# A change to a kernel

A Trainium2 kernel in raw Bass. Each change is traced through the code before it is run; then its result is given, and at the end why.

## The inputs

From the reference program:

~~~python
D_MODEL = 1024
BATCH = 1
SEQ = 256
DEPTH = 2
GRID_W = 64
N_Q_HEADS = 8
N_KV_HEADS = 2
HEAD_DIM = 64
Q_BLOCK = 128
ROPE_THETA = 10000.0
ATTN_WIDTH = N_Q_HEADS * HEAD_DIM
KV_WIDTH = N_KV_HEADS * HEAD_DIM
SGU_GROUPS = 8
SGU_WIDTH = 512
SGU_GROUP_DIM = SGU_WIDTH // SGU_GROUPS
SGU_CHUNK = 128
Q_END = ATTN_WIDTH
K_END = Q_END + KV_WIDTH
V_END = K_END + KV_WIDTH
Z_END = V_END + 2 * SGU_WIDTH
GA_END = Z_END + D_MODEL
IN_COLS = GA_END + D_MODEL
N_EXPERTS = 64
TOP_K = 8
N_GROUPS = 8
TOPK_GROUPS = 4
EXPERT_FF = 256
SHARED_FF = 256
ROUTED_SCALE = 2.5
MOE_BLOCK = 128
ALPHA = (2 * DEPTH) ** 0.25
BETA = (8 * DEPTH) ** -0.25
CTX_LEN = 256
N_MIXERS = 2
N_ATT = (DEPTH + 1) // 2
N_RWKV = DEPTH // 2
ATT_Q_HEADS = D_MODEL // HEAD_DIM
ATT_KV_HEADS = ATT_Q_HEADS // 4
ATT_GROUP = ATT_Q_HEADS // ATT_KV_HEADS
WINDOW = 128
BLOCK = 128
ROPE_BASE = 10000.0
RWKV_HEADS = D_MODEL // HEAD_DIM
DECAY_LORA = 64
ICLR_LORA = 64
GATE_LORA = 128
D_FF = 4 * D_MODEL
def setup_inputs(seed=0):
    out = dict(first_inputs(seed))
    for name, value in second_inputs(seed + 1).items():
        if name != "x":
            out[name + "_2"] = value
    return out
def setup_inputs(seed=0):
    import zlib
    import numpy as np
    out = dict(_drawn_inputs(seed))
    spreads = {}
    factors = {'q_scale': 8.0,
     'k_scale': 8.0,
     'sgu_ln_g': 8.0,
     'sgu_ln_b': 8.0,
     'b_spatial': 8.0,
     'w_branch_a': 2.785,
     'att_q_gain_2': 8.0,
     'att_k_gain_2': 8.0,
     'att_sink_2': 8.0,
     'rwkv_w1_2': 5.009,
     'rwkv_w2_2': 4.826,
     'rwkv_gn_g_2': 2.769,
     'rwkv_gn_b_2': 28.036}
    for name, (base, spread) in spreads.items():
        noise = np.random.default_rng([zlib.crc32(name.encode()), seed]).standard_normal(out[name].shape)
        drawn = base * np.exp(spread * noise) if base else spread * noise
        out[name] = jnp.asarray(drawn.astype(out[name].dtype))
    for name, factor in factors.items():
        out[name] = (out[name] * factor).astype(out[name].dtype)
    return out
~~~

## The kernel

This version passes the check below. Parts that the changes do not touch are left out, as marked.

~~~python
import math
from itertools import chain, groupby
from contextlib import ExitStack
import numpy as np
import concourse.bass as bass
from concourse import mybir
from concourse.alu_op_type import AluOpType as ALU
ACT = mybir.ActivationFunctionType
F32 = mybir.dt.float32
F32R = mybir.dt.float32r
AX = mybir.AxisListType.X
ALPHA = 4.0 ** 0.25
# ... lines 13 to 21 left out
NQ = NR // 2
# ... lines 23 to 45 left out
        self.sem, self.at, self.n = sem, at, 0
    def __call__(self, key=None, by=1):
# ... lines 48 to 57 left out
        self.tiles, self.of = tiles, {}
        self.restart()
    def restart(self):
        self.freed, self.turn, self.among = [() for _ in self.tiles], 0, range(8)
    def take(self, key, *freed):
        i = self.among[self.turn % len(self.among)]
        self.turn += 1
        return self.hold(i, key, *freed)
    def hold(self, i, key, *freed):
        old, self.freed[i], self.of[key] = self.freed[i], freed, self.tiles[i]
        return self.tiles[i], old
class Slots:
    def __init__(self, tiles, places, landed):
        self.places, self.tiles, self.landed, self.of, self.at = places, tiles, landed, {}, {}
        self.restart()
    def restart(self):
        self.used, self.turn, self.size = [() for _ in self.tiles], 0, NRING
    def take(self, key, used):
        i = self.turn % self.size
        self.turn = i + 1
        old, self.used[i], self.of[key], self.at[key] = self.used[i], used, self.tiles[i], self.places[i]
        return i, self.tiles[i], old
# ... lines 80 to 91 left out
    def act(self, out, in_, func, key=None, bias=0.0, scale=1.0, accum=None):
        more = {} if accum is None else {"accum_out": accum}
        self.e.wait_ge(*self.done.now())
        self.e.activation(out, in_, func, bias=bias, scale=scale, **more).then_inc(*self.done(key))
    def cp(self, out, in_, key=None):
        self.act(out, in_, ACT.Copy, key)
    def fma(self, out, in_, scale, bias, key=None):
        self.act(out, in_, ACT.Identity, key, bias=bias, scale=scale)
# ... lines 100 to 102 left out
    def tt(self, out, a, b, op, key=None):
        self.e.wait_ge(*self.done.now())
        self.e.tensor_tensor(out, a, b, op).then_inc(*self.done(key))
    def stt(self, out, a, s, b, op0, op1, key=None):
        self.e.wait_ge(*self.done.now())
        self.e.scalar_tensor_tensor(out, a, s, b, op0, op1).then_inc(*self.done(key))
    def ts(self, out, a, s1, s2, op0, op1, key=None):
# ... lines 110 to 112 left out
    def fma(self, out, in_, scale, bias, key=None):
        self.ts(out, in_, scale, bias, ALU.mult, ALU.add, key)
    def red(self, out, a, op, key=None):
        self.e.wait_ge(*self.done.now())
        self.e.tensor_reduce(out, a, AX, op).then_inc(*self.done(key))
    def rcp(self, out, a, key=None):
        self.e.wait_ge(*self.done.now())
        self.e.reciprocal(out, a).then_inc(*self.done(key))
    def cp(self, out, a, key=None):
        self.e.wait_ge(*self.done.now())
        self.e.tensor_copy(out, a).then_inc(*self.done(key))
    def ms(self, out, value, key=None):
        self.e.wait_ge(*self.done.now())
        self.e.memset(out, value).then_inc(*self.done(key))
    def top8(self, out, a, key=None):
        self.e.wait_ge(*self.done.now())
        self.e.max(out, a).then_inc(*self.done(key))
    def drop8(self, out, vals, a, imm, key=None):
        self.e.wait_ge(*self.done.now())
        self.e.match_replace(out, vals, a, imm).then_inc(*self.done(key))
    def bns(self, out, a, key=None):
        self.e.wait_ge(*self.done.now())
        self.e.bn_stats(out, a).then_inc(*self.done(key))
    def bna(self, out, a, key=None):
        self.e.wait_ge(*self.done.now())
        self.e.bn_aggr(out, a).then_inc(*self.done(key))
    def scan(self, out, a, b, key=None):
        self.e.wait_ge(*self.done.now())
        self.e.tensor_tensor_scan(out, a, b, 0.0, ALU.mult, ALU.add).then_inc(*self.done(key))
def bc(a, dim, n):
    dims = [list(d) for d in a.ap]
    dims.insert(dim, [0, n])
    return bass.AP(a.tensor, a.offset, dims)
# ... lines 146 to 148 left out
    ins = None
    for i, (a, b) in enumerate(pairs):
        ins = pe.matmul(out, a, b, start=start and i == 0, stop=stop and i == len(pairs) - 1)
    return ins
def program(nc, D, out):
    ctx = ExitStack()
    with ctx:
        def sb(name, n):
            return ctx.enter_context(nc.sbuf_tensor(name, [128, n], F32))
        at = Values()
# ... lines 159 to 165 left out
        XS = sb("XS", 2048)
        ident = sb("ident", 128)
        ones = sb("ones", 128)
        eps5 = sb("eps5", 1)
        eps6 = sb("eps6", 1)
# ... lines 171 to 182 left out
        psum = Banks([ctx.enter_context(nc.psum_tensor(f"ps{i}", [128, 512], F32)) for i in range(8)])
# ... lines 184 to 187 left out
        made = signal("pe_made")
# ... lines 189 to 198 left out
        VO = D["voff"]
        rw, rb, ltri, tri = (routing[:, i:j] for i, j in ((0, 512), (512, 576), (576, 640), (640, 832)))
        gate = [gates[:, 0:1024], gates[:, 1024:2048]]
        cr = condr[:, :].rearrange("p (k c) -> p k c", k=8)
        mv2 = mod2[:, :].rearrange("p (l v k s) -> p l v k s", l=2, v=6, k=8)
        XC = gates
        X = [XS[:, :].rearrange("p (k t) -> p k t", k=8), XC[:, :].rearrange("p (k t) -> p k t", k=8)]
# ... lines 206 to 209 left out
        def vec(name, n=8):
            o = VO[name]
            return vecs[:, o:o + n]
        def keep_warm(pe, b, n):
            for _ in range(n):
                pe.matmul(b[:, 0:256], ident[:, :], condr[:, 0:256], start=True, stop=True)
# ... lines 216 to 222 left out
        def load(sp, key, used, src, parts=None, also=()):
            i, tile, old = weights.take(key, [used, *also])
            for use in old:
                sp.wait_ge(*at[use])
            if i >= NRING + NAPART and weights.fresh is not None:
                ended(sp, weights.fresh, "pe", "act", "dve")
                weights.fresh = None
            dst = tile[:, 0:src.shape[1]] if parts is None else tile.rearrange("p (a b) -> p a b", a=parts)
            sp.dma_start(dst, src).then_inc(*weights.landed[i](key, 16))
        def freed(pe, old):
            for key in old:
                reach(pe, *at[key])
        def reach(pe, sem, n):
            if reached.get(sem, 0) < n:
                pe.wait_ge(sem, n)
                reached[sem] = n
        VECTORS = [(0, v) for v in range(6)] + [(1, v) for v in range(6)]
        FROM = (2, 8, 12)
# ... lines 241 to 981 left out
        ACC = 4
# ... lines 983 to 1002 left out
        def rounds(l):
            for p in range(-1, NR):
                Q = (p + 3) // 2 if p % 2 else (p + 2) // 2
# ... lines 1006 to 1012 left out
        def expert_rows(eng, name, l, e, first=FIRST):
# ... lines 1014 to 1037 left out
        def moe_pe(pe, l):
# ... lines 1039 to 1121 left out
            for p, new, Q, ks in rounds(l):
# ... lines 1123 to 1159 left out
                if p < 0:
                    places()
                    for i in range(4):
                        _, old = psum.hold(ACC + i, ("sum", l, i), ("sum out", l, i))
# ... lines 1164 to 1178 left out
                def block():
                    for e in range(64):
                        for t in range(2):
                            _, old = psum.hold((p % 2, 2)[t], ("over gu", l, e, t), ("over h", l, e, t))
# ... lines 1183 to 1210 left out
                if new == SHARE:
                    _, old = psum.hold(p % 2, ("shared up", l), ("shared h", l, 1))
# ... lines 1213 to 1308 left out
        def moe_dve(dve, l):
# ... lines 1310 to 1319 left out
            both = E.HX[:, 512:768].rearrange("p (g r c) -> p g r c", g=16, r=2)
            sums = E.HX[:, 0:512].rearrange("p (g d c) -> p g d c", g=16, d=4)
# ... lines 1322 to 1401 left out
            for p, new, Q, ks in rounds(l):
# ... lines 1403 to 1436 left out
                if new == SHARE:
                    dve.wait_ge(*at["shared a", l])
                    dve.wait_ge(*at["shared up", l])
# ... lines 1440 to 1443 left out
                    dve.wait_ge(*at["shared turned", l])
# ... lines 1445 to 1450 left out
            for nh in range(2):
                dve.wait_ge(*at["added", l, NR - 1, nh])
# ... lines 1453 to 1456 left out
            for t in range(2):
# ... lines 1458 to 1461 left out
                dve.wait_ge(*at["ln root", ("moe", l), t])
# ... lines 1463 to 1466 left out
        def norm_pe(pe, key, s, sq, *waits):
# ... lines 1468 to 1470 left out
            group(pe, b[:, 0:256], [(ones[:, :], sq[:, k, :]) for k in range(8)]).then_inc(*made((key, "squares", s)))
        def norm_act(act, do, key, l, which, s, sq, R, AB, dst_of, *waits):
# ... lines 1473 to 1478 left out
        def norm_root(act, do, key, s, R):
            act.wait_ge(*at[key, "squares", s])
            do.act(R, psum.of[key, "squares", s][:, 0:256], ACT.Sqrt, (key, "root", s), bias=eps6[:, 0:1],
                   scale=1.0 / 1024)
        def norm_scale(act, do, key, l, which, s, sq, AB, dst_of):
            ab = AB[:, s * 8:s * 8 + 8]
            act.wait_ge(*at[key, "scaled", s])
# ... lines 1486 to 1490 left out
        def norm_factor(dve, do, key, l, which, s, R, AB):
            ab = AB[:, s * 8:s * 8 + 8]
            do.stt(ab, mv2[:, l, 3 * which + 1, :, s], 1.0, vec(f"n{which + 1}g{l}"), ALU.add, ALU.mult)
            dve.wait_ge(*at[key, "root", s])
# ... lines 1495 to 1500 left out
        def eighths_act(act, do, key, l, which, streams, m, added):
            for k in range(8):
                act.wait_ge(*at[*added, k])
                if k == 0:
                    do.act(m.Rs[streams[0]][:, 0:1], eps6[:, 0:1], ACT.Sqrt)
                for s in streams:
                    do.act(m.sq[s][:, k, :], X[s][:, k, :], ACT.Square, (key, "squared", s, k))
            for s in streams:
                norm_root(act, do, key, s, m.Rs[s])
            for k in range(1, 8, 2):
                for s in streams:
                    act.wait_ge(*at[key, "scaled", s, k // 2])
                    do.fma(m.dst_of(s, k), m.sq[s][:, k, :], m.AB[:, s * 8 + k:s * 8 + k + 1],
                           mv2[:, l, 3 * which, k, s:s + 1], (key, "normed", s, k))
        def eighths_pe(pe, key, streams, m):
            banks = []
            for s in streams:
                b, old = psum.take((key, "squares", s), (key, "root", s))
                freed(pe, old)
                banks.append(b)
            for k in range(8):
                for s, b in zip(streams, banks):
                    reach(pe, *at[key, "squared", s, k])
                    ins = pe.matmul(b[:, 0:256], ones[:, :], m.sq[s][:, k, :], start=k == 0, stop=k == 7)
                    if k == 7:
                        ins.then_inc(*made((key, "squares", s)))
        def eighths_dve(dve, do, key, l, which, streams, m):
            for s in streams:
                norm_factor(dve, do, key, l, which, s, m.Rs[s], m.AB)
            for q in range(4):
                f = slice(2 * q, 2 * q + 2)
                for s in streams:
                    do.tt(m.sq[s][:, f, :], X[s][:, f, :], bc(m.Rs[s], 1, 2), ALU.mult, (key, "scaled", s, q))
                for s in streams:
                    k = 2 * q
                    do.fma(m.dst_of(s, k), m.sq[s][:, k, :], m.AB[:, s * 8 + k:s * 8 + k + 1],
                           mv2[:, l, 3 * which, k, s:s + 1], (key, "normed", s, k))
        def normed(eng, key, s):
            eng.wait_ge(*at[key, "normed", s, 6])
            eng.wait_ge(*at[key, "normed", s, 7])
# ... lines 1541 to 1547 left out
        PRODUCTS = (1, 2, 6, 7, 5, 3, 4)
        FREES = {1: "t1", 2: "c11", 3: "c12", 4: "c21", 5: "c22", 6: "u2", 7: "u3"}
        PAIRS = [[(s, j) for s in streams for j in range(16)] for streams in ((1, 0), (0,))]
        class MlpMemory:
            def __init__(self, nseg):
                self.n = nseg * 128
                if nseg == 2:
                    x, ring, tokens, ab, left, temps, ctx_, rs, raw1 = (
# ... lines 1556 to 1559 left out
                else:
                    tokens, sq, rs, ab, x, ring, left, temps, rows, spread, diag = (
# ... lines 1562 to 1580 left out
            def dst_of(self, s, k):
                j, e = k // 2, k % 2
                part = self.raw[j // self.per][:, e, :, j % self.per, :]
# ... lines 1584 to 1591 left out
            def half(self, kk, h):
                return self.h1[h][:, kk, :] if self.n == 256 else self.h1[0][:, kk, h * 128:h * 128 + 128]
        MLP = [MlpMemory(2), MlpMemory(1)]
# ... lines 1595 to 1599 left out
        def mlp_sp(sp, pump, l):
# ... lines 1601 to 1606 left out
            for m, (s, j) in enumerate(PAIRS[l]):
                load(sp, ("mlp2", l, m), out_done(l, m), D["mlp2"][l, j])
                if s:
                    later_sp(sp, 16 + m)
        def hidden_left(l, i, p, j):
            k = weights.of["mlp1", l, i].rearrange("p (j e c n) -> p j e c n", j=4, e=2, c=2)
# ... lines 1613 to 1626 stand in the diff
                    reach(pe, *at["sums", l, i, p])
# ... lines 1628 to 1635 stand in the diff
            s, j = PAIRS[l][n]
            m, w = MLP[l], weights.of["mlp2", l, n].rearrange("p (e h c) -> p e h c", e=2, h=2)
            h, ring = m.h1[s], m.ring[n % 2]
            left = [v[:, j % 2 * 128:j % 2 * 128 + 128] for v in m.left[n // 2 % 2]]
            t0, t1 = slice(0, 128), slice(128, 256)
            operands = {1: (h[:, 2 * j, t0], w[:, 0, 0, :]), 2: (h[:, 2 * j + 1, t0], w[:, 1, 0, :]), 3: (left[2], w[:, 1, 1, :]),
# ... lines 1642 to 1645 left out
            for p, seat in zip(PRODUCTS, seats):
                if j == 0:
                    _, old = psum.hold(seat, ("p", l, "out", s, p), (FREES[p], l, "out", s))
# ... lines 1649 to 1670 left out
        def rows_pe(pe, n):
# ... lines 1672 to 1674 left out
            for i in range(4):
# ... lines 1676 to 1679 left out
                else:
                    t, h = divmod(n - 2, 2)
                    ins = pe.transpose(b[:, o], X[0][:, 4 * h + i, t * 128:t * 128 + 128], ident[:, :])
            ins.then_inc(*made(("rows", n)))
        def mlp_pe(pe, pump, l, nseg):
# ... lines 1685 to 1693 stand in the diff
            psum.among = ((psum.turn + 7) % 8,)
            for n, (s, j) in enumerate(PAIRS[l]):
# ... lines 1696 to 1699 left out
                if l == 0 and n == 21:
                    eighths_pe(pe, ("scan", 1), [1], R)
                if l and 1 <= n < 7:
                    rows_pe(pe, n - 1)
                out_pe(pe, l, n, seats)
            psum.turn, psum.among = psum.among[0], range(8)
# ... lines 1706 to 1712 stand in the diff
                    h = h[:, 2 * i:2 * i + 2, :]
                    do.act(h, h, ACT.Relu)
                    do.act(h, h, ACT.Square, ("squared", l, i) if k == nseg - 1 else None)
            def first_term(key, t1):
# ... lines 1717 to 1737 left out
        def combined_dve(dve, do, key, t1, u, c11, c12, c21, c22):
# ... lines 1739 to 1742 left out
            dve.wait_ge(*at["t1", *key])
# ... lines 1744 to 1762 left out
        def mlp_pool(pool, l, before):
            do = VectorSteps(pool, filled)
            pool.wait_ge(*at[*before])
            for i in range(16):
                sums_pool(pool, do, l, i)
        def right_dve(dve, do, l, n):
            w = weights.of["mlp2", l, n].rearrange("p (e h c) -> p e h c", e=2, h=2)
            t1, t2, t4 = MLP[l].ring[n % 2]
# ... lines 1771 to 1776 left out
        def left_dve(dve, do, l, q):
# ... lines 1778 to 1780 left out
            dve.wait_ge(*at["squared", l, j + 1])
# ... lines 1782 to 1787 left out
        def tokens_dve(dve, do, l, nseg):
            m = MLP[l]
            for s in range(nseg):
                dve.wait_ge(*at[("mlp", l), "normed", s, 7])
            parts = [(r, *(t[q] for t in m.tokens)) for q, r in enumerate(m.raw)]
            for r, t1, t2, t4 in parts:
                do.tt(t1, r[:, 0, 1], r[:, 0, 0], ALU.subtract)
            for r, t1, t2, t4 in parts:
                do.tt(t2, r[:, 1, 1], t1, ALU.subtract, ("tokens", l, 6) if r is m.raw[-1] else None)
            for r, t1, t2, t4 in parts:
                do.tt(r[:, 0, 1], r[:, 1, 1], r[:, 0, 1], ALU.subtract, ("tokens", l, 7) if r is m.raw[-1] else None)
            for r, t1, t2, t4 in parts:
                do.tt(t4, t2, r[:, 1, 0], ALU.subtract, ("tokens", l, 4) if r is m.raw[-1] else None)
            if at.counting:
                at.known["tokens", l, 5] = at["tokens", l, 6]
        def back_dve(dve, do, s, q):
            dve.wait_ge(*at["back", s, q])
            for kk in range(2):
                k = 2 * q + kk
                x = X[s][:, k, :]
                do.stt(x, psum.of["back", s, q][:, kk * 256:kk * 256 + 256], mv2[:, 0, 5, k, s:s + 1], x, ALU.mult, ALU.add,
                       ("mlp added", 0, s, k))
        def mlp_dve(dve, pump, l, nseg, before):
            do, m, pairs = VectorSteps(dve, formed), MLP[l], PAIRS[l]
# ... lines 1812 to 1819 stand in the diff
                    right_dve(dve, do, l, i - 14)
                if i == 14:
# ... lines 1822 to 1871 left out
        class AttentionMemory:
            def first(self, h):
# ... lines 1874 to 1926 left out
        def turning_pe(pe, s, src, warm=0):
# ... lines 1928 to 1940 left out
        def attention_pe(pe, pump):
# ... lines 1942 to 1949 left out
            ins.then_inc(*made(("qkv", "squares", 1)))
# ... lines 1951 to 2001 left out
        def attention_act(act):
# ... lines 2003 to 2009 left out
            for k in range(1, 8, 2):
                act.wait_ge(*at["qkv", "scaled", 1, k // 2])
# ... lines 2012 to 2017 left out
            for i, t in BLOCKS:
# ... lines 2019 to 2023 left out
                if i != 5:
                    act.wait_ge(*at["head sums", i, t])
# ... lines 2026 to 2032 left out
        def attention_dve(dve, pump):
# ... lines 2034 to 2055 left out
            for i, t in BLOCKS:
# ... lines 2057 to 2060 left out
                dve.wait_ge(*at["qkv squares", i, t])
# ... lines 2062 to 2070 left out
                dve.wait_ge(*at["head root", i, t])
# ... lines 2072 to 2079 left out
            def context_added(i, x):
                if (i, x) in OUT_AT:
# ... lines 2082 to 2084 left out
                    do.stt(x, psum.of["attended", mt, 1][:, 0:256], mv2[:, 0, 2, mt, 1:2], x, ALU.mult, ALU.add,
                           ("attention added", mt, "context"))
            attend_dve(dve, pump, b_heads(), context_added)
            for mt in range(8):
                dve.wait_ge(*at["attended", mt, 0])
                add_gated(do, 0, 0, mt, psum.of["attended", mt, 0], 1, ("attention added", mt))
# ... lines 2091 to 2096 stand in the diff
                    0, *[2048] * 7, 512, 512, 1088, 128, 8)
                self.base = 7 * 2048 + 1024 + 1088 + 128 + 8
                self.r, self.k, self.kk, self.b = (v8(a) for a in (r, k_, kk, b_))
# ... lines 2100 to 2125 left out
            def read(self, r, ks):
                d, t0, t1 = READS[r]
                return self.Y[d][:, ks, t0:t1]
# ... lines 2129 to 2132 left out
        R = ScanMemory()
# ... lines 2134 to 2150 left out
        SB = [ScanBuffers(d) for d in range(2)]
# ... lines 2152 to 2203 left out
        def features_pe(pe, s):
# ... lines 2205 to 2241 left out
            ins.then_inc(*made(("kk sums", s)))
# ... lines 2243 to 2245 left out
            if s == 0:
                for d in range(2):
# ... lines 2248 to 2252 left out
                    group(pe, b[:, 0:256], [(w[:, k, :], R.xg[:, k, :]) for k in range(8)]).then_inc(*made(("gate low", d)))
                for d in range(2):
# ... lines 2255 to 2257 left out
                    for q in range(4):
# ... lines 2259 to 2264 left out
                        ins.then_inc(*made(("gate up", d, q)))
# ... lines 2266 to 2268 left out
        def spread_pe(pe, key, rows, ready, warm=0):
            for j in range(4):
                _, old = psum.take((key, "spread", j), (key, "spread out", j))
# ... lines 2272 to 2280 left out
        def spread_dve(dve, do, key, dst, done=None):
# ... lines 2282 to 2327 left out
        def decays_act(act, s, d, j, c):
            do, m, sums = ScalarSteps(act, acted), SB[d], R.sg[d][:, :, c * 64:c * 64 + 64]
# ... lines 2330 to 2356 left out
        def mix(do, s, m, dst, ks=range(8)):
# ... lines 2358 to 2420 left out
        def in_turn(s, first, second, beside=()):
# ... lines 2422 to 2435 left out
        def steps(s, d):
            order = list(chunks(d))
# ... lines 2438 to 2447 left out
        def seat(a, o):
# ... lines 2449 to 2453 left out
        def scan_pe(pe, s, d):
# ... lines 2455 to 2490 left out
            def read(y, G, away):
                for a, o in each_head():
                    k, i = seat(a, o)
                    r = other(k) if away else k
                    yield pe.matmul(y[a // 4][o, a % 4, :], m.VU[a // 4][r, i, :], G[r, i, 1, :],
                                    start=not away and a % 4 == 0, stop=away and a % 4 == 3)
# ... lines 2497 to 2506 left out
            def to_state(dz):
                for a, o in each_head():
                    _, i = seat(a, o)
# ... lines 2510 to 2633 left out
        def scan_act(act, s, d):
# ... lines 2635 to 2642 left out
            def shifted_bonus(q):
                act.wait_ge(*at["bonus", "out", q])
                for k in (2 * q, 2 * q + 1):
                    do.act(R.bonus[:, k, :], R.bonus[:, k, :], ACT.Identity, ("bonus shifted", q) if k % 2 else None,
                           bias=vec("gn_b")[:, k:k + 1])
            for j, c, _, after in steps(s, d):
# ... lines 2649 to 2659 left out
                for lev in range(1, 5):
                    if (s, d, j) == (0, 0, 2):
                        act.wait_ge(*at["rk", lev])
                        for k in (2 * lev - 2, 2 * lev - 1):
                            do.act(R.bonus[:, k, :], R.bonus[:, k, :], ACT.Copy, ("bonus part", lev) if k % 2 else None,
                                   scale=vec("r_k")[:, k:k + 1])
# ... lines 2666 to 2699 left out
        def scan_dve(dve, s, d):
# ... lines 2701 to 2703 left out
            def from_the_end(c):
                sums = R.sg[d][:, :, c * 64:c * 64 + 64]
                do.tt(m.Ep[:, :, 1:65], bc(sums[:, :, 63], 2, 64), sums, ALU.subtract)
                do.cp(m.Ep[:, :, 0], sums[:, :, 63], ("from the end", s, d, c))
            def scaled(j, c):
# ... lines 2709 to 2720 left out
            for j, c, z, after in steps(s, d):
# ... lines 2722 to 2752 left out
                for lev in range(1, 5):
# ... lines 2754 to 2758 left out
                    if (s, d, j) == (0, 0, 3):
                        q = lev - 1
                        dve.wait_ge(*at["wide out", 0, 2, 3])
                        dve.wait_ge(*at["bonus", q])
# ... lines 2763 to 2784 left out
        def scan_pool(pool, s, d):
            do, m = VectorSteps(pool, filled), SB[d]
            def grown(j, c):
# ... lines 2788 to 2790 left out
                elif d == 0 and s == 0:
                    pool.wait_ge(*at["gate low", 1])
# ... lines 2793 to 2798 left out
            for j, c, z, after in steps(s, d):
# ... lines 2800 to 2810 left out
                for lev in range(1, 5):
# ... lines 2812 to 2816 left out
                    if (s, d, j) == (0, 0, 1):
                        pool.wait_ge(*at["gate low", 1])
                        do.tt(R.bonus[:, 2 * lev - 2:2 * lev, :], R.rec[:, 2 * lev - 2:2 * lev, :], R.k[:, 2 * lev - 2:2 * lev, :],
                              ALU.mult, ("rk", lev))
                    if (s, d, j) == (0, 0, 3):
                        f = slice(2 * lev - 2, 2 * lev)
                        for e in range(2):
                            pool.wait_ge(*at["gate up out", e, 3])
# ... lines 2825 to 2828 left out
                for q in range(2):
                    if (s, d, j) == (0, 0, 3):
                        for i in (2 * q, 2 * q + 1):
                            f = slice(2 * i, 2 * i + 2)
                            pool.wait_ge(*at["bonus shifted", i])
# ... lines 2834 to 2861 left out
        def ahead_act(act):
            do, ab = ScalarSteps(act, acted), R.AB[:, 0:8]
            act.wait_ge(*at["mlp added", 0, 0, 7])
# ... lines 2865 to 2871 left out
            for k in range(1, 8, 2):
                act.wait_ge(*at[AHEAD, "scaled", 0, k // 2])
# ... lines 2874 to 2882 left out
        def ahead_dve(dve):
# ... lines 2884 to 2887 left out
            dve.wait_ge(*at[AHEAD, "root", 0])
# ... lines 2889 to 2898 left out
            for q in range(4):
                f = slice(2 * q, 2 * q + 2)
                dve.wait_ge(*at[AHEAD, "normed", 0, 2 * q + 1])
# ... lines 2902 to 2910 left out
            for k in range(8):
                do.stt(R.mix0[:, k, :], xx[:, k, :], vec("mu0")[:, k:k + 1], h[:, k, :], ALU.mult, ALU.add, ("mix", 0, 0, k))
                yield
        def per_bank(r):
            return 8 if r == 2 else 2
# ... lines 2916 to 2928 stand in the diff
                ins.then_inc(*made(("mean", r, q)))
        def centred_dve(dve, do, r, qs):
            w = per_bank(r)
            for q in qs:
                y = R.read(r, slice(w * q, w * q + w))
                dve.wait_ge(*at["mean", r, q])
                do.stt(y, banked(r, psum.of["mean", r, q], w), -1.0 / 64, y, ALU.mult, ALU.add, ("centred", r, q))
        def squares_act(act, do, r, qs):
            w = per_bank(r)
            for q in qs:
# ... lines 2939 to 2946 stand in the diff
                    reach(pe, *at["square", r, k // per_bank(r)])
                ins = head_sum(pe, b, k, R.tq[r])
            ins.then_inc(*made(("var sums", r)))
        def root_act(act, do, r):
            act.wait_ge(*at["var sums", r])
            do.act(R.var[r], banked(r, psum.of["var sums", r], 1)[:, 0, :], ACT.Sqrt, ("var root", r), bias=epsg[:, 0:1],
                   scale=1.0 / 64)
# ... lines 2954 to 2962 stand in the diff
            for h in range(2):
                for j in range(4):
                    ins = pe.matmul(banked(r, psum.of["factors", r, j], 2)[:, h, :], R.gained[h][32 * j:32 * j + 32, :],
# ... lines 2966 to 2981 stand in the diff
            for h in range(2):
                mean_pe(pe, 0, (2 * h, 2 * h + 1))
                yield
# ... lines 2985 to 2993 stand in the diff
            do.act(R.var[0][:, 0:1], epsg[:, 0:1], ACT.Sqrt)
            yield
# ... lines 2996 to 3003 left out
        def read_dve(dve):
            do = VectorSteps(dve, formed)
            centred_dve(dve, do, 1, range(4))
            yield
# ... lines 3008 to 3056 stand in the diff
            sp.wait_ge(*at["decays summed", 0, 1])
            sp.dma_start(scanm[:, 0:256], D["gained_heads"]).then_inc(*tables["gained"]("gained", 16))
            for i in range(4):
# ... lines 3060 to 3066 stand in the diff
            for s in (1, 0):
                features_pe(pe, s)
                ways = [chain(scan_pe(pe, s, 0), read_pe(pe)) if s == 0 else with_ahead(scan_pe(pe, s, 0), ahead_pe(pe)),
# ... lines 3070 to 3087 stand in the diff
                features_act(act, s, before)
                ways = [chain(scan_act(act, s, 0), read_act(act)) if s == 0 else with_ahead(scan_act(act, s, 0), ahead_act(act)),
                        scan_act(act, s, 1)]
                in_turn(s, *ways, between(chain(idle(1 - s), values_act(act, s)), ways[1], 5))
# ... lines 3092 to 3097 stand in the diff
            for s, before in ((1, ("mlp", 0)), (0, ("scan", 1))):
                features_dve(dve, s, before)
                ways = [chain(scan_dve(dve, s, 0), read_dve(dve)) if s == 0 else with_ahead(scan_dve(dve, s, 0), ahead_dve(dve)),
# ... lines 3101 to 3117 stand in the diff
            sp.dma_start(cond[:, :], D["cond"]).then_inc(*tables["cond"]("cond", 16))
            pump = sp_pump(sp)
            for l in range(2):
# ... lines 3121 to 3170 left out
        def pool(gp):
            gp.memset(ident[:, :], 0.0).then_inc(*filled("zeros"))
            gp.wait_ge(*at["zeros"])
            gp.affine_select(out=ident[:, :], in_=ident[:, :], compare_op=ALU.not_equal, fill=1.0, base=0,
                             pattern=[[-1, 128]], channel_multiplier=1).then_inc(*filled("ident"))
            gp.dma_start(ltri, D["ltri"].partition_broadcast(128)).then_inc(*tables["ltri"]("ltri", 16))
            gp.dma_start(tri, D["tri"]).then_inc(*tables["tri"]("tri", 16))
            gp.wait_ge(*at["mod piece", 4 * FROM[0] - 1])
# ... lines 3179 to 3181 left out
            moe_pool(gp, 0)
            gate_bias(gp, 1, 2)
            mixer_pool(gp, 1)
            gate_bias(gp, 1, 5)
            moe_pool(gp, 1)
# ... lines 3187 to 3193 stand in the diff
        for engine in (sync, tensor, scalar, vector, pool):
            engine(rehearsal)
        at.counting = False
# ... lines 3197 to 3216 left out
def both(a, f):
    return np.stack([f(a[l]) for l in range(a.shape[0])])
def layout(I):
    I = {k: np.asarray(v) for k, v in I.items()}
# ... lines 3221 to 3278 left out
    order = np.zeros((128, 353), np.float32)
    later = sorted(range(len(FIRST), 64), key=lambda e: (-CAPS[e], e))
    order[:, list(range(len(FIRST))) + later] = np.arange(64)
    bias = 63.0 - np.arange(64)
    bias[list(FIRST)] = 2.0 ** 20 * (len(FIRST) - np.arange(len(FIRST)))
# ... lines 3284 to 3298 left out
def layout2(I):
    A = {}
    first = cols_i(I["ada_w_2"][0])[0:20]
# ... lines 3302 to 3339 left out
    def half(m_):
# ... lines 3341 to 3354 left out
    D, given = {}, {}
    for name, a in arrays.items():
        D[name] = nc.dram_tensor("in_" + name, a.shape, F32, kind="ExternalInput").ap()
# ... lines 3358 to 3363 left out
~~~

## The check

Each version is built for the chip and then run in the instruction-level simulator with its race detector on. The run must end, and the outputs must be finite and agree with the reference within bounds. A version can fail by a data race, a semaphore race, a deadlock, NaN or inf, wrong values, a read of memory that it has not written, or a refusal by the build. The simulator fills memory that was never written with NaN and refuses most reads of bytes that still belong to an earlier tile.

## Change 1, to the kernel above

~~~diff
--- before.py
+++ after.py
@@ -1613,14 +1613,10 @@
             if p in (3, 5, 6):
                 return MLP[l].ring[i % 2][{5: 0, 6: 1, 3: 2}[p]][:, j * 128:j * 128 + 128]
             return k[:, j, {1: 0, 2: 1, 4: 1, 7: 0}[p], {1: 0, 2: 0, 4: 1, 7: 1}[p], :]
-        def hidden_pe(pe, l, i):
+        def hidden_pe(pe, l, i, products=PRODUCTS):
             m = MLP[l]
-            if i == 0:
-                b, old = psum.take(("mlp warm", l))
-                freed(pe, old)
-                keep_warm(pe, b, (12, 6)[l])
             reach(pe, *at["mlp1", l, i])
-            for p in PRODUCTS if i else (1, 2, 3, 6, 7, 5, 4):
+            for p in products:
                 b, old = psum.take(("p", l, i, p), (FREES[p], l, i))
                 freed(pe, old)
                 if p in (6, 7, 5, 3):
@@ -1628,8 +1624,10 @@
                 if i == 0 and p in (6, 7, 5, 4):
                     reach(pe, *at["tokens", l, p])
                 for j in range(4):
-                    if i == 0 and p in (1, 2, 3):
+                    if i == 0 and l == 0 and p in (1, 2, 3):
                         reach(pe, *at[("mlp", l), "normed", m.n // 256 if p == 3 else 0, 2 * j + (p != 1)])
+                    if i == 0 and l == 1 and p in (1, 2, 3):
+                        reach(pe, *at["half normed", int(p != 3), 2 * j + (p != 1)])
                     ins = pe.matmul(b[:, 0:m.n], hidden_left(l, i, p, j), m.moving(p, j), start=j == 0, stop=j == 3)
                 ins.then_inc(*made(("p", l, i, p)))
         def out_pe(pe, l, n, seats):
@@ -1685,9 +1683,17 @@
             m = MLP[l]
             if l == 0:
                 pump.until(1, 0, 3, 4)
-            eighths_pe(pe, ("mlp", l), range(nseg), m)
+            if l == 0:
+                eighths_pe(pe, ("mlp", l), range(nseg), m)
+                b, old = psum.take(("mlp warm", l))
+                freed(pe, old)
+                keep_warm(pe, b, 12)
+                hidden_pe(pe, l, 0, (1, 2, 3, 6, 7, 5, 4))
+            else:
+                hidden_pe(pe, l, 0, (1, 2, 6, 5, 4))
             for i in range(16):
-                hidden_pe(pe, l, i)
+                if i:
+                    hidden_pe(pe, l, i)
                 if l == 0:
                     later_mods_pe(pe, i)
             seats = [(psum.turn + i) % 8 for i in range(7)]
@@ -1706,7 +1712,8 @@
             end(("mlp", l), "pe", made)
         def mlp_act(act, l, nseg, before):
             do, m = ScalarSteps(act, acted), MLP[l]
-            eighths_act(act, do, ("mlp", l), l, 1, range(nseg), m, (before + " added",))
+            if l == 0:
+                eighths_act(act, do, ("mlp", l), l, 1, range(nseg), m, (before + " added",))
             def squares(i):
                 act.wait_ge(*at["c21", l, i])
                 for k, h in enumerate(m.h1):
@@ -1812,8 +1819,9 @@
             ended(dve, before, "pe", "act")
             if l == 0:
                 pump.until(1, 0, 3, 4)
-            eighths_dve(dve, do, ("mlp", l), l, 1, range(nseg), m)
-            tokens_dve(dve, do, l, nseg)
+            if l == 0:
+                eighths_dve(dve, do, ("mlp", l), l, 1, range(nseg), m)
+                tokens_dve(dve, do, l, nseg)
             for i in range(16):
                 combined_dve(dve, do, (l, i), m.t1[i % 2], m.u, *(m.half(2 * i + e, h) for e in range(2) for h in range(2)))
                 if i > 13:
@@ -2091,6 +2099,7 @@
             end("attention", "dve", formed)
         READS = (0, 0, 256), (1, 64, 256), (1, 0, 64)
         READ_AT = 3, 1, 0
+        PARTS = slice(128, 256), slice(0, 128)
         class ScanMemory:
             def __init__(self):
                 r, k_, kk, b_, sg0, sg1, vT, z0, z1, self.cs, self.bo, self.kvec = carve(
@@ -2916,13 +2925,11 @@
         def banked(r, b, w):
             n = READS[r][2] - READS[r][1]
             return b[:, 0:w * n].rearrange("p (k t) -> p k t", k=w)
-        def bank_at(seat, key, *freed_by):
-            return psum.take(key, *freed_by) if seat is None else psum.hold((psum.turn + seat) % 8, key, *freed_by)
-        def mean_pe(pe, r, qs, seat=None):
+        def mean_pe(pe, r, qs):
             w = per_bank(r)
             reach(pe, *at["y out", 0, READS[r][0], READ_AT[r], 1])
             for q in qs:
-                b, old = bank_at(seat, ("mean", r, q), ("centred", r, q))
+                b, old = psum.take(("mean", r, q), ("centred", r, q))
                 freed(pe, old)
                 for c in range(w):
                     ins = pe.matmul(banked(r, b, w)[:, c, :], R.bo, R.read(r, w * q + c), start=True, stop=True)
@@ -2939,8 +2946,8 @@
                 f = slice(w * q, w * q + w)
                 act.wait_ge(*at["centred", r, q])
                 do.act(R.tq[r][:, f, :], R.read(r, f), ACT.Square, ("square", r, q))
-        def variance_pe(pe, r, seat=None):
-            b, old = bank_at(seat, ("var sums", r), ("var root", r))
+        def variance_pe(pe, r):
+            b, old = psum.take(("var sums", r), ("var root", r))
             freed(pe, old)
             for k in range(8):
                 if k % per_bank(r) == 0:
@@ -2954,9 +2961,9 @@
         def inverse_dve(dve, do, r):
             dve.wait_ge(*at["var root", r])
             do.rcp(R.var[r], R.var[r], ("var inverse", r))
-        def factors_pe(pe, r, seat=None):
+        def factors_pe(pe, r):
             for j in range(4):
-                _, old = bank_at(None if seat is None else seat + j, ("factors", r, j), ("factored", r, j))
+                _, old = psum.take(("factors", r, j), ("factored", r, j))
                 freed(pe, old)
             reach(pe, *at["gained"])
             reach(pe, *at["var inverse", r])
@@ -2966,16 +2973,13 @@
                                     R.var[r][32 * j:32 * j + 32, :], start=True, stop=True)
                     if h:
                         ins.then_inc(*made(("factors", r, j)))
-        def scaled_dve(dve, do, r):
+        def scaled_dve(dve, do, r, t, key):
+            d, t0, t1 = READS[r]
             for j in range(4):
-                y = R.read(r, slice(j, 8, 4))
+                y = R.Y[d][:, j:8:4, t]
                 dve.wait_ge(*at["factors", r, j])
-                do.tt(y, y, banked(r, psum.of["factors", r, j], 2), ALU.mult, ("factored", r, j))
-        def gated_dve(do, r):
-            d, t0, t1 = READS[r]
-            y = R.read(r, slice(0, 8))
-            do.tt(y, y, R.G[d][:, :, t0:t1], ALU.mult, ("gate used", r))
-            do.tt(y, y, R.shared[:, :, t0:t1], ALU.add)
+                f = banked(r, psum.of["factors", r, j], 2)[:, :, t.start - t0:t.stop - t0]
+                do.tt(y, y, f, ALU.mult, (key, r, j))
         def read_pe(pe):
             mean_pe(pe, 1, range(4))
             yield
@@ -2985,9 +2989,12 @@
             for r in (1, 0):
                 variance_pe(pe, r)
                 yield
-            for r in (1, 0):
-                factors_pe(pe, r)
-                yield
+            factors_pe(pe, 1)
+            yield
+            keep_warm(pe, psum.of["var sums", 0], 4)
+            yield
+            factors_pe(pe, 0)
+            yield
         def read_act(act):
             do = ScalarSteps(act, acted)
             act.wait_ge(*at["mean", 1, 0])
@@ -3008,49 +3015,114 @@
             for h in range(2):
                 centred_dve(dve, do, 0, (2 * h, 2 * h + 1))
                 yield
+            gated_dve(dve, do, 1)
             yield
-            for r in (1, 0):
-                inverse_dve(dve, do, r)
-                yield
+            inverse_dve(dve, do, 1)
+            yield
+            yield
+            inverse_dve(dve, do, 0)
+            scaled_dve(dve, do, 1, PARTS[0], "first factored")
+            yield
             for i in range(4):
                 dve.wait_ge(*at["gated bonus", i])
-            scaled_dve(dve, do, 1)
+            y = R.Y[1][:, :, PARTS[0]]
+            do.tt(y, y, R.shared[:, :, PARTS[0]], ALU.add)
+            for q in range(4):
+                dve.wait_ge(*at["gated half", q])
+            scaled_dve(dve, do, 0, PARTS[0], "first factored")
+            both_dve(do, 0)
             yield
-            scaled_dve(dve, do, 0)
-            gated_dve(do, 1)
-            yield
+        def gated_dve(dve, do, r):
+            w, y = per_bank(r), R.read(r, slice(0, 8))
+            d, t0, t1 = READS[r]
+            for q in range(8 // w):
+                dve.wait_ge(*at["square", r, q])
+            do.tt(y, y, R.G[d][:, :, t0:t1], ALU.mult, ("gate used", r))
         def gated_pool(pool):
             do = VectorSteps(pool, filled)
+            for q in range(4):
+                f = slice(2 * q, 2 * q + 2)
+                pool.wait_ge(*at["square", 0, q])
+                do.tt(R.Y[0][:, f, :], R.Y[0][:, f, :], R.G[0][:, f, :], ALU.mult, ("gated half", q))
+            for j in range(4):
+                f, t = slice(j, 8, 4), PARTS[1]
+                pool.wait_ge(*at["factored", 0, j])
+                do.tt(R.Y[0][:, f, t], R.Y[0][:, f, t], R.shared[:, f, t], ALU.add, ("bonus added", j))
+        def both_dve(do, part):
+            t = PARTS[part]
             for j in range(4):
                 f = slice(j, 8, 4)
-                pool.wait_ge(*at["factored", 0, j])
-                do.tt(R.Y[0][:, f, :], R.Y[0][:, f, :], R.G[0][:, f, :], ALU.mult, ("gated half", j))
-        def output_pe(pe, mt, part, ks):
+                do.tt(R.Y[0][:, f, t], R.Y[0][:, f, t], R.Y[1][:, f, t], ALU.add, ("both", part, j))
+        def output_pe(pe, part, mt):
             i, c = mt // 2, mt % 2
-            t = (slice(64, 256), slice(0, 64))[part]
             w = weights.of["rw_o", i].rearrange("p (k c) -> p k c", k=8)
             reach(pe, *at["rw_o", i])
-            if part:
-                b = psum.of["read out", i]
-                reach(pe, *at["read out begun", 2 * i + 1])
-            elif c == 0:
-                b, old = bank_at((6, 7, 0, 1)[i], ("read out", i), ("read out added", 2 * i + 1))
+            if c == 0:
+                _, old = psum.take(("read out", part, i), ("read out added", part, 2 * i + 1))
                 freed(pe, old)
-            else:
-                b = psum.of["read out", i]
-            for n, k in enumerate(ks):
-                reach(pe, *at["both", part, 0 if part else k % 4])
-                ins = pe.matmul(b[:, c * 256 + t.start:c * 256 + t.stop], w[:, k, c * 128:c * 128 + 128], R.Y[0][:, k, t],
+            b = psum.of["read out", part, i]
+            for n, k in enumerate((0, 4, 1, 5, 2, 6, 3, 7)):
+                reach(pe, *at["both", part, k % 4])
+                ins = pe.matmul(b[:, c * 128:c * 128 + 128], w[:, k, c * 128:c * 128 + 128], R.Y[0][:, k, PARTS[part]],
                                 start=n == 0, stop=n == 7)
-            ins.then_inc(*made(("read out", mt) if part else ("read out half", mt)))
-        def both_dve(do, part, ks, t, key):
-            do.tt(R.Y[0][:, ks, t], R.Y[0][:, ks, t], R.Y[1][:, ks, t], ALU.add, ("both", part, key))
-        def output_added(dve, do, mt, part):
-            t = (slice(64, 256), slice(0, 64))[part]
-            x, o = X[0][:, mt, t], mt % 2 * 256
-            dve.wait_ge(*at["read out" if part else "read out half", mt // 2 * 2 + 1])
-            do.stt(x, psum.of["read out", mt // 2][:, o + t.start:o + t.stop], mv2[:, 1, 2, mt, 0:1], x, ALU.mult, ALU.add,
-                   ("read out added" if part else "read out begun", mt))
+            if c:
+                ins.then_inc(*made(("read out", part, i)))
+        def output_dve(dve, do, part, i):
+            dve.wait_ge(*at["read out", part, i])
+            for c in range(2):
+                mt = 2 * i + c
+                x = X[0][:, mt, PARTS[part]]
+                do.stt(x, psum.of["read out", part, i][:, c * 128:c * 128 + 128], mv2[:, 1, 2, mt, 0:1], x, ALU.mult, ALU.add,
+                       ("read out added", part, mt))
+        class HalfNorm:
+            m = MLP[1]
+            def dst(self, part, k):
+                j, e = k // 2, k % 2
+                return self.m.raw[j // self.m.per][:, e, 1 - part, j % self.m.per, :]
+            def square_act(self, act, do, part, i):
+                f, t = slice(2 * i, 2 * i + 2), PARTS[part]
+                act.wait_ge(*at["read out added", part, 2 * i + 1])
+                do.act(self.m.sq[0][:, f, t], X[0][:, f, t], ACT.Square, ("half squared", part, i))
+            def squares_pe(self, pe, part):
+                b, old = psum.take(("half squares", part), ("half root", part))
+                freed(pe, old)
+                for k in range(8):
+                    reach(pe, *at["half squared", part, k // 2])
+                    ins = pe.matmul(b[:, 0:128], ones[:, :], self.m.sq[0][:, k, PARTS[part]], start=k == 0, stop=k == 7)
+                ins.then_inc(*made(("half squares", part)))
+            def root_act(self, act, do, part):
+                act.wait_ge(*at["half squares", part])
+                do.act(self.m.Rs[0][:, PARTS[part]], psum.of["half squares", part][:, 0:128], ACT.Sqrt, ("half root", part),
+                       bias=eps6[:, 0:1], scale=1.0 / 1024)
+            def factor_dve(self, do):
+                do.stt(self.m.AB[:, 0:8], mv2[:, 1, 4, :, 0], 1.0, vec("n2g1"), ALU.add, ALU.mult)
+            def scaled_dve(self, dve, do, part):
+                m, t = self.m, PARTS[part]
+                dve.wait_ge(*at["half root", part])
+                do.rcp(m.Rs[0][:, t], m.Rs[0][:, t])
+                for q in range(4):
+                    f, k = slice(2 * q, 2 * q + 2), 2 * q
+                    do.tt(m.sq[0][:, f, t], X[0][:, f, t], bc(m.Rs[0][:, t], 1, 2), ALU.mult, ("half scaled", part, q))
+                    do.fma(self.dst(part, k), m.sq[0][:, k, t], m.AB[:, k:k + 1], mv2[:, 1, 3, k, 0:1], ("half normed", part, k))
+            def scaled_act(self, act, do, part):
+                m = self.m
+                for q in range(4):
+                    k = 2 * q + 1
+                    act.wait_ge(*at["half scaled", part, q])
+                    do.fma(self.dst(part, k), m.sq[0][:, k, PARTS[part]], m.AB[:, k:k + 1], mv2[:, 1, 3, k, 0:1],
+                           ("half normed", part, k))
+            def later_tokens_dve(self, dve, do):
+                dve.wait_ge(*at["half normed", 0, 7])
+                r = self.m.raw[0]
+                do.tt(r[:, 0, 1], r[:, 1, 1], r[:, 0, 1], ALU.subtract, ("tokens", 1, 7))
+            def tokens_dve(self, dve, do):
+                dve.wait_ge(*at["half normed", 1, 7])
+                r, (t1, t2, t4) = self.m.raw[0], (t[0] for t in self.m.tokens)
+                do.tt(t2, r[:, 0, 1], r[:, 0, 0], ALU.add, ("tokens", 1, 6))
+                do.tt(t1, r[:, 1, 1], t2, ALU.subtract, ("tokens", 1, 5))
+                do.tt(t4, t2, r[:, 1, 0], ALU.subtract, ("tokens", 1, 4))
+        HALF = HalfNorm()
+        EARLY = 7, 3
         def rwkv_sp(sp):
             features_sp(sp, 1)
             features_sp(sp, 0)
@@ -3060,7 +3132,7 @@
                 if i == 3:
                     weights.size, weights.turn = 4, 3
                     weights.used[3] = [("ar", 0, 1, 0), ("rk", 4)]
-                load(sp, ("rw_o", i), ("read out", 2 * i + 1), D["rw_o"][i])
+                load(sp, ("rw_o", i), ("read out", 1, i), D["rw_o"][i])
             weights.size, weights.turn = NRING, 4
             weights.used[4] = [("gate used", 2)]
         def rwkv_pe(pe):
@@ -3070,18 +3142,24 @@
                         scan_pe(pe, s, 1)]
                 in_turn(s, *ways, chain(idle(1 - s), wide_pe(pe, s, 2, R.mixed[3])))
                 end(("scan", s), "pe", made)
-            order = 0, 4, 1, 5, 2, 6, 3, 7
-            mean_pe(pe, 2, [0], 0)
-            output_pe(pe, 0, 0, order)
-            variance_pe(pe, 2, 1)
-            output_pe(pe, 1, 0, order)
-            factors_pe(pe, 2, 2)
-            for mt in range(2, 8):
-                output_pe(pe, mt, 0, order)
+            mean_pe(pe, 2, [0])
+            output_pe(pe, 0, 0)
+            output_pe(pe, 0, 1)
+            variance_pe(pe, 2)
+            output_pe(pe, 0, 2)
+            factors_pe(pe, 2)
+            for mt in range(3, 8):
+                output_pe(pe, 0, mt)
             for mt in range(8):
-                output_pe(pe, mt, 1, order)
-            psum.turn += 2
+                if mt == 2:
+                    HALF.squares_pe(pe, 0)
+                output_pe(pe, 1, mt)
             end("read out", "pe", made)
+            hidden_pe(pe, 1, 0, EARLY)
+            HALF.squares_pe(pe, 1)
+            b, old = psum.take(("mlp warm", 1))
+            freed(pe, old)
+            keep_warm(pe, b, 8)
         def rwkv_act(act):
             do = ScalarSteps(act, acted)
             for s, before in ((1, ("mlp", 0)), (0, ("scan", 1))):
@@ -3092,6 +3170,15 @@
                 end(("scan", s), "act", acted)
             squares_act(act, do, 2, [0])
             root_act(act, do, 2)
+            for i in range(4):
+                HALF.square_act(act, do, 0, i)
+            HALF.square_act(act, do, 1, 0)
+            HALF.root_act(act, do, 0)
+            HALF.scaled_act(act, do, 0)
+            for i in range(1, 4):
+                HALF.square_act(act, do, 1, i)
+            HALF.root_act(act, do, 1)
+            HALF.scaled_act(act, do, 1)
             end("read out", "act", acted)
         def rwkv_dve(dve):
             do = VectorSteps(dve, formed)
@@ -3101,17 +3188,25 @@
                         scan_dve(dve, s, 1)]
                 in_turn(s, *ways, chain(decays_dve(dve, s, 1), opening(ways[1], 3)))
                 end(("scan", s), "dve", formed)
+            centred_dve(dve, do, 2, [0])
+            scaled_dve(dve, do, 1, slice(64, 128), "factored")
+            scaled_dve(dve, do, 0, PARTS[1], "factored")
+            gated_dve(dve, do, 2)
+            inverse_dve(dve, do, 2)
+            scaled_dve(dve, do, 2, slice(0, 64), "factored")
             for j in range(4):
-                dve.wait_ge(*at["gated half", j])
-                both_dve(do, 0, slice(j, 8, 4), slice(64, 256), j)
-            centred_dve(dve, do, 2, [0])
-            inverse_dve(dve, do, 2)
-            scaled_dve(dve, do, 2)
-            gated_dve(do, 2)
-            both_dve(do, 1, slice(0, 8), slice(0, 64), 0)
-            for part in range(2):
-                for mt in range(8):
-                    output_added(dve, do, mt, part)
+                dve.wait_ge(*at["bonus added", j])
+            both_dve(do, 1)
+            HALF.factor_dve(do)
+            for i in range(4):
+                output_dve(dve, do, 0, i)
+            output_dve(dve, do, 1, 0)
+            HALF.scaled_dve(dve, do, 0)
+            HALF.later_tokens_dve(dve, do)
+            for i in range(1, 4):
+                output_dve(dve, do, 1, i)
+            HALF.scaled_dve(dve, do, 1)
+            HALF.tokens_dve(dve, do)
             end("read out", "dve", formed)
         def sync(sp):
             sp.dma_start(vecs[:, :], D["vecs"]).then_inc(*tables["vecs"]("vecs", 16))
@@ -3187,7 +3282,7 @@
             attention_pool(gp)
             mlp_pool(gp, 0, ("attended", 1, 0))
             rwkv_pool(gp)
-            mlp_pool(gp, 1, ("read out half", 1))
+            mlp_pool(gp, 1, ("read out", 0, 0))
             rows_pool(gp)
         rehearsal = Rehearsal()
         weights.fresh = None
~~~

### Trace

1. The hunks in order.
- `hidden_pe`: takes a product list. The warm bank moves out. For l=1 the waits become "half normed".
- `mlp_pe`: l=1 runs products (1, 2, 6, 5, 4) for i=0, with (7, 3) issued earlier.
- `mlp_act`, `mlp_dve`: the norm and tokens are done here only for l=0.
- `PARTS`: tokens 128:256, then 0:128.
- `mean_pe`, `variance_pe`, `factors_pe`: `bank_at` seats become plain `psum.take`.
- `scaled_dve`: takes a column range and a signal key.
- `read_pe`: `keep_warm` on the bank of "var sums" 0, between the two factor groups.
- `read_dve`, `gated_dve`, `gated_pool`, `both_dve`: the gate is applied before the factors. Only PARTS[0] is scaled inside the scan loop.
- `output_pe`, `output_dve`, `HalfNorm`: outputs and the second norm by halves.
- `rwkv_sp`, `rwkv_pe`, `rwkv_act`, `rwkv_dve`: new tails.
- `pool`: MLP 1 starts after ("read out", 0, 0).

2. Token algebra for l=1. `dst` puts part 0 in half 1 and part 1 in half 0. `later_tokens_dve` makes r01' = r11 - r01. Then t2 = r01' + r00 = r11 - (r01 - r00), the old t2. t1 = r11 - t2 = r01 - r00, and t4 = t2 - r10. All values agree with the old ones. Product 3 waits for half normed 0 at 2j+1. Products 1 and 2 wait for part 1 at 2j and 2j+1. "tokens" 1 with 7, 6, 5, 4 all receive keys. This closes.

3. Banks of the early products. Let product 7 have turn U. Then 3 has U+1, the half squares U+2, warm U+3, products 1, 2, 6, 5 U+4 to U+7, and product 4 U+8, which is the bank of product 7. It is freed by "u3". By its name u3 follows products 1, 6 and 7, all issued before 4. The body of `combined_dve` is left out, but nothing printed makes u3 need product 4. No fault is visible.

4. Scaling arithmetic. For r=1, t0=64, so PARTS[0] reads factor columns 64:192 and slice(64, 128) reads 0:64. For r=0 the ranges are 128:256 and 0:128. For r=2 it is 0:64. Every column is scaled once. `gated_dve` waits for the squares before it overwrites Y, and `gated_pool` does the same for Y[0]. `scaled_dve(0, PARTS[0])` follows waits for "gated half" 0 to 3. The values close.

5. Who frees the factor banks? `factors_pe` says `psum.take(("factors", r, j), ("factored", r, j))` for j = 0..3, so each r holds four banks until ("factored", r, j). `scaled_dve` now signals `(key, r, j)`. In `read_dve` both calls pass "first factored". The key "factored" for r=1 and r=0 is signalled only in the tail of `rwkv_dve`, after `in_turn`: `scaled_dve(dve, do, 1, slice(64, 128), "factored")` and `scaled_dve(dve, do, 0, PARTS[1], "factored")`. Holding the banks so long is right for the data, because the remaining columns are still to be read. Is there a bank left for what the PE does next?

6. By hand, with factors 1 at turns T to T+3 over `range(8)`. Those are four banks, first bank T mod 8.
- If x scan takes come before factors 0, its turns are T+4+x to T+7+x.
- For x = 0 the two groups fill all eight banks.
- For x = 1 the last factors-0 take is T+8, the bank of ("factors", 1, 0). `freed(pe, old)` then waits for ("factored", 1, 0). The DVE reaches that only after the last part of `read_dve`, where `scaled_dave(0, PARTS[0], ...)` waits for ("factors", 0, j). The PE has not made it, so this is a cycle.
- For x of 5 or more a scan step itself takes that bank inside the loop, and waits for a DVE instruction queued after the whole loop.

7. Correction to step 6: the call named there is `scaled_dve(dve, do, 0, PARTS[0], "first factored")`. The finding does not change. Factors 0 can proceed only if its four banks differ from those of factors 1, whatever subset `among` gives during the scan. Four and four are all eight banks.

8. The best case, x = 0, goes on to the tail. The PE's next bank use is `mean_pe(pe, 2, [0])`: `b, old = psum.take(("mean", r, q), ("centred", r, q))`, then `freed(pe, old)`. Every bank is now owned by a ("factored", 1, j) or ("factored", 0, j); in rotation it is ("factored", 1, 0). The PE waits for it before the mean matmuls.
The DVE tail begins with `centred_dve(dve, do, 2, [0])`, which does `dve.wait_ge(*at["mean", r, q])` with r=2, q=0. The two `scaled_dve(..., "factored")` calls stand behind it on the same in-order queue. So the PE waits for factored 1, 0, that waits behind centred 2, and centred 2 waits for mean 2 from the PE. No other engine signals "factored". The cycle closes with any choice of bank.

9. Could something clear the ownership? `restart` empties `freed`, and the bodies of `in_turn` and `end` are left out. `end(("scan", s), "pe", made)` is given only the PE's own signal, and no printed line restarts `psum` between the factors and the mean. The earlier version did not meet this: `read_dve` issued `scaled_dve(dve, do, 1)` and `scaled_dve(dve, do, 0)` in the loop, both signalling "factored", so the banks were released before the tail.

10. `keep_warm(pe, psum.of["var sums", 0], 4)` writes a bank without waiting for ("var root", 0). `factors_pe(pe, 1)` waits for ("var inverse", 1), not for ("var root", 0). If ACT still reads that bank, it is a PSUM collision as the Trainium skill's PSUM page describes. If the bank was taken again, live data is overwritten. Scan steps between the yields may order the root; those lines are left out. This is possible, not certain.

11. The pool now starts MLP 1 after ("read out", 0, 0), which the PE makes before `variance_pe(pe, 2)` reads R.tq[2]. Formerly "read out half" 1 came after it. Whether MLP[1].ring overlaps tq[2] depends on carve lines left out. HalfNorm also writes sq and raw while R.Y is in use, with the same gap. These stay open.

12. Weighing. The bank cycle of steps 6 to 8 holds for every number of scan takes and every schedule, unless an unseen line clears bank ownership. The warm-up write of step 10 is a possible race shortly before it, and the layout questions of step 11 cannot be settled. The forecast is a deadlock between PE and DVE over the factor banks, at the mean of r=2 or earlier at factors 0.

Verdict before the run: it deadlocks (chance of passing: 12 in 100).

### Result

The version failed with a data race.

~~~text
PsumBankConflict: PSUM bank conflict (core 0): PE WRITE(ps7) and the earlier Activation READ(ps7) both use PSUM bank 7, partitions 0-31, and nothing orders them: the earlier instruction is Activation instruction #1136 and engine PE is only synchronized with Activation instructions through #1135.
Prior Instruction I-40263 : ACT Activation wait:S[act_did]>=1135 out=[dt.float32@arena_set+18632:[[45384, 128], [1, 256]]] in=[dt.float32@ps7_set:[[512, 128], [1, 256]], dt.float32@epsg_set:[[1, 128], [1, 1]], 0.015625, 0] func=ActivationFunctionType.Sqrt  update:S[act_did]++1
Current Instruction I-29165 :  PE Matmult out=[dt.float32@ps7_set:[[512, 128], [1, 256]]] in=[dt.float32@condr_set:[[256, 128], [1, 256]], dt.float32@ident_set:[[128, 128], [1, 128]]] start_tensor_calc=True stop_tensor_calc=True tile_size=(128, 128) tile_position=(0, 0) 
~~~

## Trying a fix

Step 10 found it: ps7 is the bank of "var sums" 0, Activation #1136 is its "var root" 0 read, and PE knows only #1135 when `keep_warm` writes. PE must reach that root. The cycle of step 8 needs both "factored" calls ahead of `centred_dve` 2.

~~~diff
--- before.py
+++ after.py
@@ -2992,4 +2992,5 @@
             factors_pe(pe, 1)
             yield
+            reach(pe, *at["var root", 0])
             keep_warm(pe, psum.of["var sums", 0], 4)
             yield
@@ -3189,7 +3190,7 @@
                 in_turn(s, *ways, chain(decays_dve(dve, s, 1), opening(ways[1], 3)))
                 end(("scan", s), "dve", formed)
-            centred_dve(dve, do, 2, [0])
             scaled_dve(dve, do, 1, slice(64, 128), "factored")
             scaled_dve(dve, do, 0, PARTS[1], "factored")
+            centred_dve(dve, do, 2, [0])
             gated_dve(dve, do, 2)
             inverse_dve(dve, do, 2)
~~~

The root needs only #1135, already known to PE, and sums made earlier, so the new wait closes no cycle. The moved calls need only factors 1 and 0 and touch columns apart from read 2, so the bank of its mean comes free. A deadlock remains if scan takes fall between the factor groups. Unprinted layouts under `HalfNorm` and the earlier pool start may hide a race. Passing is somewhat likelier than not. Chance of passing: 60 in 100.

The patched version deadlocked.

~~~text
DeadlockException: Deadlock detected!
simulate(): machine quiescent with 5 timeline(s) still parked — deadlock:
  Core 0: DVE waits for PE, PE waits for DVE.
  The program has branches, so an instruction said to be still to come may never run.
  Core 0: DVE is stuck at I-48772 (EventSemaphore, just before kernel.py:105): pe_made (Sem105) is 1571 and must be >= 1572. PE I-29228 (Matmult, kernel.py:2972) would add 1, but comes 6 instructions after I-29222, where PE is stuck; 160 more instructions would add to it.
  Core 0: PE is stuck at I-29222 (EventSemaphore, just before kernel.py:2972): dve_did (Sem107) is 2512 and must be >= 2521. DVE I-48773 (TensorTensor, kernel.py:105) would add 1, but comes 1 instruction after I-48772, where DVE is stuck; 292 more instructions would add to it.
[cut]
~~~

### A second try, on top of the first

The race of the first try is gone. Its reordering fell short, for a cycle inside the scan loop now shows. PE stops at I-29222 in `factors_pe` for dve_did 2521; DVE holds 2512 and waits for the product I-29228. From 2513, four tensor_tensor calls of `scaled_dve` for read 0 and four of `both_dve` end at 2520, so 2521 is ("factored", 1, 0), still in the tail. Scan takes likely fall between the groups: factors 0 then reuse factors 1 banks, as step 6 allows. The change set this off by moving "factored" out of `read_dve`. Both calls must return there: read 1 before any wait on factors 0, read 0 after `both_dve`, so later scan takes cannot meet held banks either. The message is cut after PE.

~~~diff
--- before.py
+++ after.py
@@ -3024,4 +3024,5 @@
             inverse_dve(dve, do, 0)
             scaled_dve(dve, do, 1, PARTS[0], "first factored")
+            scaled_dve(dve, do, 1, slice(64, 128), "factored")
             yield
             for i in range(4):
@@ -3033,4 +3034,5 @@
             scaled_dve(dve, do, 0, PARTS[0], "first factored")
             both_dve(do, 0)
+            scaled_dve(dve, do, 0, PARTS[1], "factored")
             yield
         def gated_dve(dve, do, r):
@@ -3190,6 +3192,4 @@
                 in_turn(s, *ways, chain(decays_dve(dve, s, 1), opening(ways[1], 3)))
                 end(("scan", s), "dve", formed)
-            scaled_dve(dve, do, 1, slice(64, 128), "factored")
-            scaled_dve(dve, do, 0, PARTS[1], "factored")
             centred_dve(dve, do, 2, [0])
             gated_dve(dve, do, 2)
~~~

Factors 0 now wait only for DVE work that needs factors 1, and every factor bank is released before the tail, so the mean of read 2 finds one. Column ranges and the gate's order stay as they were, and the halves of the change remain. Scan order in left-out lines, memory shared by `HalfNorm` with live tiles, and the earlier pool start could still fail. These unseen layouts are the main doubt. Chance of passing: 66 in 100.

The patched version passed the check.

The runs confirm that the race and the loop deadlock are gone; the patched version was not run on a chip. The first try's `reach` of ("var root", 0) cures the race; moving the scaling calls that signal "factored" for reads 1 and 0 from the tail back into `read_dve` cures the loop deadlock. "Both calls must return there" is too strong: moving read 1's call is enough to break the shown cycle. The first try's "needs both" is likewise too strong. The scan takes between the groups were a guess at left-out lines.

## Why change 1 failed

The checker's rule is that two engines' uses of one bank and quadrant need an order. Before the change, the printed writes of `read_pe` took a bank and called `freed`. The added `keep_warm` did neither. For the deadlock: a signal that frees a bank must not queue behind work that needs that bank; `read_dve` once gave both. On a chip, the Trainium skill's PSUM page says, such a write meeting a ScalarE read raises `PSUM_COLLISION` and spoils the read.

The trace in hindsight. Step 10 quoted the faulty line and the missing wait for ("var root", 0), but left it "possible, not certain". Step 12 ranked the bank cycle above it, while admitting that the write comes "shortly before". The race checker needs only a missing order, not an actual overlap in time, and neither a printed wait nor a bank claim supplied one.

Steps 5 to 8 described a real second fault, which the race hid. The first try's run showed it at factors 0, as step 6 allows for takes between the groups, and not at the mean of read 2. Step 8 is therefore a case that this schedule did not reach. The first try treated only step 8, although step 6 had already placed a possible wait before the tail.

The questions of step 11 raised no fault in the patched version's run.

To carry over. When a change adds a dummy or warm-up matmul into an existing PSUM bank, find the key that the bank's last reader signals. Check that, before the write, the PE waits for that key or for something ordered after it; the matching key of another index does not by itself serve. Check also that the bank has not been taken again. When it moves the signal that frees a bank, check every later take of that bank against what now stands in front of the signal.
